# A change to a kernel

A Trainium2 kernel in raw Bass. Each change is traced through the code before it is run; then its result is given, and at the end why.

## The inputs

From the reference program:

~~~python
D_MODEL = 1024
BATCH = 1
SEQ = 2048
DEPTH = 1
DEC_BATCH = 8
DEC_SEQ = 4
PAST_LEN = 16384
PAGE_SIZE = 128
MIX_W = D_MODEL
H_GLA = 4
DV_GLA = MIX_W // 2 // H_GLA
DK_GLA = DV_GLA // 2
GLA_RANK = 16
GLA_TAU = 16.0
H_GDN = 4
DK_GDN = MIX_W // 2 // H_GDN
DV_GDN = DK_GDN
GDN_CONV_W = 4
D_FF = ((8 * D_MODEL // 3) + 127) // 128 * 128
FFN_CONV_W = 3
CHUNK = 32
EPS = 1e-6
GLA_QK = H_GLA * DK_GLA
GLA_V = H_GLA * DV_GLA
GDN_QK = H_GDN * DK_GDN
GDN_V = H_GDN * DV_GDN
GDN_CONV_C = 2 * GDN_QK + GDN_V
IN_SIZES = [GLA_QK, GLA_QK, GLA_V, GLA_V, GLA_RANK, GDN_CONV_C, GDN_V, H_GDN, H_GDN]
N_IN = sum(IN_SIZES)
IN_IDX = list(np.cumsum(IN_SIZES)[:-1].tolist())
kernel_name = "hymba_gla_gdn_convffn_step"
_drawn_inputs = setup_inputs
def setup_inputs(seed: int = 0) -> dict:
    key = jax.random.key(seed)
    ks = jax.random.split(key, 24)
    nrm = jax.random.normal
    f32 = jnp.float32
    dt_min, dt_max = 0.001, 0.1
    dt0 = jnp.exp(jax.random.uniform(ks[13], (DEPTH, H_GDN), f32) * (np.log(dt_max) - np.log(dt_min)) + np.log(dt_min))
    return {
        "x_prompt": nrm(ks[0], (BATCH, SEQ, D_MODEL), f32),
        "x_sample": nrm(ks[1], (DEC_BATCH, DEC_SEQ, D_MODEL), f32),
        "state_gla": 0.3 * nrm(ks[2], (DEPTH, DEC_BATCH, H_GLA, DK_GLA, DV_GLA), f32),
        "state_gdn": 0.1 * nrm(ks[3], (DEPTH, DEC_BATCH, H_GDN, DK_GDN, DV_GDN), f32),
        "state_gdn_conv": nrm(ks[4], (DEPTH, DEC_BATCH, GDN_CONV_W - 1, GDN_CONV_C), f32),
        "state_ffn_conv": nrm(ks[5], (DEPTH, DEC_BATCH, FFN_CONV_W - 1, 2 * D_FF), f32),
        "norm1_g": 1.0 + 0.02 * nrm(ks[6], (DEPTH, D_MODEL), f32),
        "w_in": nrm(ks[7], (DEPTH, D_MODEL, N_IN), f32) * D_MODEL ** -0.5,
        "gla_w_a2": nrm(ks[8], (DEPTH, GLA_RANK, GLA_QK), f32) * GLA_RANK ** -0.5,
        "gla_b_a": 0.1 * nrm(ks[9], (DEPTH, GLA_QK), f32),
        "gla_norm_g": 1.0 + 0.02 * nrm(ks[10], (DEPTH, DV_GLA), f32),
        "gdn_conv_w": nrm(ks[11], (DEPTH, GDN_CONV_W, GDN_CONV_C), f32) * GDN_CONV_W ** -0.5,
        "gdn_a_log": jnp.log(jax.random.uniform(ks[12], (DEPTH, H_GDN), f32, 1.0, 16.0)),
        "gdn_dt_bias": dt0 + jnp.log(-jnp.expm1(-dt0)),
        "gdn_norm_g": 1.0 + 0.02 * nrm(ks[14], (DEPTH, DV_GDN), f32),
        "w_out": nrm(ks[15], (DEPTH, MIX_W, D_MODEL), f32) * MIX_W ** -0.5,
        "norm2_g": 1.0 + 0.02 * nrm(ks[16], (DEPTH, D_MODEL), f32),
        "w_up": nrm(ks[17], (DEPTH, D_MODEL, 2 * D_FF), f32) * D_MODEL ** -0.5,
        "ffn_conv_w": nrm(ks[18], (DEPTH, FFN_CONV_W, 2 * D_FF), f32) * FFN_CONV_W ** -0.5,
        "w_down": nrm(ks[19], (DEPTH, D_FF, D_MODEL), f32) * D_FF ** -0.5,
        "norm_f_g": 1.0 + 0.02 * nrm(ks[20], (D_MODEL,), f32),
    }
def setup_inputs(seed=0):
    import zlib
    import numpy as np
    out = dict(_drawn_inputs(seed))
    spreads = {}
    factors = {'gla_norm_g': 6.229, 'gdn_norm_g': 7.196, 'norm2_g': 2.864, 'norm_f_g': 2.95}
    for name, (base, spread) in spreads.items():
        noise = np.random.default_rng([zlib.crc32(name.encode()), seed]).standard_normal(out[name].shape)
        drawn = base * np.exp(spread * noise) if base else spread * noise
        out[name] = __import__('jax').numpy.asarray(drawn.astype(out[name].dtype))
    for name, factor in factors.items():
        out[name] = (out[name] * factor).astype(out[name].dtype)
    return out
~~~

## The kernel

This version passes the check below. Parts that the changes do not touch are left out, as marked.

~~~python
import math
from contextlib import ExitStack
import concourse.bass as bass
from concourse import mybir
F32 = mybir.dt.float32
I32 = mybir.dt.int32
ALU = mybir.AluOpType
ACT = mybir.ActivationFunctionType
AX_X = mybir.AxisListType.X
D = 1024
T = 2048
NB, TS = 8, 4
S = NB * TS
C = 128
TILES = T // C
KT = D // C
# ... lines 17 to 20 left out
CT = QKV // C
# ... lines 22 to 25 left out
O_QA, O_VA, O_GA, O_LOW, O_QKV, O_Z, O_BETA, O_DEC = 0, 512, 1024, 1536, 1552, 3088, 3600, 3604
# ... lines 27 to 34 left out
DFF = 2816
FT = DFF // C
ALL = T + S
UB = 5
UW = ALL // UB
YT = TILES + 1
def mixers(nc, x_prompt, x_sample, state_gla, state_gdn, state_conv, norm1_g, w_in, w_a2, b_a,
           gla_g, conv_w, a_log, dt_bias, gdn_g, mix_t,
           gla_p, gdn_p, conv_p, gla_s, gdn_s, conv_s):
    with ExitStack() as ctx:
        def sb(name, shape, dt=F32):
            return ctx.enter_context(nc.sbuf_tensor(name, shape, dt))
        bank = [ctx.enter_context(nc.psum_tensor(f"mixer_bank{i}", [C, 512], F32)) for i in range(8)]
        w = sb("w_in_sb", [C, KT, NIN])
        ident = sb("ident", [C, C])
# ... lines 50 to 91 left out
        cv = sb("cv", [C, CT, C])
        th = sb("th", [C, CT, C])
# ... lines 94 to 121 left out
        mq_gla = after_w(8192, 2 * NB * S, 2, NB, S)
        mq_gdn = after_w(8704, H * NB * S, H, NB, S)
# ... lines 124 to 131 stand in the diff
        s_x_loaded = sem("x_loaded")
        s_masks_made = sem("masks_made")
# ... lines 134 to 152 left out
        s_tap = sem("tap")
# ... lines 154 to 247 left out
        def _(sp):
# ... lines 249 to 256 left out
            for p in range(3):
                cols = slice(p * 512, p * 512 + 512)
# ... lines 259 to 310 left out
        def _(gp):
# ... lines 312 to 351 left out
            def mixer(t, n, sample):
# ... lines 353 to 372 left out
                half = (len(levels) + 1) // 2
# ... lines 374 to 672 left out
                def fill(i, j):
                    for part in range(i, j):
                        project(m, part, C)
# ... lines 676 to 830 left out
                def fill(g):
                    if g == 0:
                        act.wait_ge(s_turned, 5 * n)
                        act.wait_ge(s_va_copied, n)
                        act.wait_ge(s_d_rel, n)
                        act.wait_ge(s_gates_silu, 2 * n)
                        act.wait_ge(s_gates_tanh, 3 * n)
                    evacuate(m, g, C)
# ... lines 839 to 851 left out
        def _(dve):
# ... lines 853 to 863 left out
            def mixer(t, n, sample, front):
# ... lines 865 to 940 left out
                for tap in (2, 3):
                    if tap:
                        dve.wait_ge(s_tap, 4 * t + tap)
                    for c in range(CT):
                        if sample:
                            src = cx[:, c, 0:NB * 7].rearrange("p (b i) -> p b i", b=NB)[:, :, tap:tap + TS]
                            dst = cv[:, c, 0:S].rearrange("p (b i) -> p b i", b=NB)
                        else:
                            src, dst = cx[:, c, tap:tap + C], cv[:, c, :]
# ... lines 950 to 971 left out
                half = (len(levels) + 1) // 2
# ... lines 973 to 1076 left out
                for a in range(len(levels)):
                    last = a == len(levels) - 1
# ... lines 1079 to 1109 left out
                dve.tensor_reduce(o_ss[0:N, 1, :], osq[1][0:N, :, :], AX_X, ALU.add).then_inc(s_o_summed, 1)
# ... lines 1111 to 1121 left out
                if sample:
# ... lines 1123 to 1136 left out
                    for pos in range(8):
# ... lines 1138 to 1140 left out
                        dve.tensor_tensor(hs_gla[r, h, 4 * q:4 * q + 4, :], hs_gla[r, h, 4 * q:4 * q + 4, :],
                                          heads(3 + pos % 2)[r], ALU.add).then_inc(s_sg_new, 1)
                    for pos in range(8):
                        h, q = divmod(pos, 2)
                        dve.wait_ge(s_sd_done, TILES + pos + 1)
                        dve.tensor_tensor(hs_gdn[:, h, 4 * q:4 * q + 4, :], hs_gdn[:, h, 4 * q:4 * q + 4, :],
                                          heads(pos % 2), ALU.add).then_inc(s_sd_new, 1)
# ... lines 1148 to 1159 left out
            with dve.Fori(1, TILES - 1) as t:
                later = dve.snap(t + 3)
                mixer(t, dve.snap(t + 1), False, (lambda: front_norm(later, C), lambda: front_out(later, C)))
            mixer(TILES - 1, TILES, False, (lambda: None, lambda: None))
            dve.tensor_copy(cx[:, :, 0:NB * 7].rearrange("p c (b i) -> p c b i", b=NB)[:, :, :, 0:3],
# ... lines 1165 to 1171 stand in the diff
        bank = [ctx.enter_context(nc.psum_tensor(f"out_bank{i}", [C, 512], F32)) for i in range(8)]
        wo = sb("wo", [C, KT, D])
        g2 = sb("g2", [C, KT])
        mx = [sb(f"mx{i}", [C, KT, C]) for i in range(2)]
        yn = [sb(f"yn{i}", [C, D]) for i in range(2)]
# ... lines 1177 to 1180 left out
        def sem(name):
            return ctx.enter_context(nc.semaphore(name))
        s_wo_loaded = sem("wo_loaded")
        s_x_in = sem("x_in")
# ... lines 1185 to 1193 left out
        s_y_lned = sem("y_lned")
        s_y_rsed = sem("y_rsed")
# ... lines 1196 to 1201 stand in the diff
        def _(sp):
            sp.dma_start(mx[0][:, :, :], mix_t.rearrange("(k p) n -> p k n", p=C)[:, :, 0:C])\
                .then_inc(s_mx_loaded[0], 16)
            for k in range(KT):
                sp.dma_start(wo[:, k, :], w_out[k * C:(k + 1) * C, :]).then_inc(s_wo_loaded, 16)
            sp.wait_ge(s_made_eps, 1)
            sp.dma_start(y[:, 0:TILES, :], x_prompt.rearrange("(t p) d -> p t d", p=C)).then_inc(s_x_in, 16)
            sp.dma_start(y[0:S, TILES, :], x_sample).then_inc(s_x_in, 16)
            sp.dma_start(g2[:, :], norm2_g.rearrange("(k p) -> p k", p=C), allow_slow_non_contiguous=True).then_inc(s_x_in, 16)
            sp.dma_start(stage[0:3, :], ffn_w).then_inc(s_cw_staged, 16)
            sp.dma_start(stage[3:19, :], state_ffn).then_inc(s_cw_staged, 16)
            src = mix_t.rearrange("(k p) n -> p k n", p=C)
            sp.dma_start(mx[1][:, :, :], src[:, :, C:2 * C]).then_inc(s_mx_loaded[1], 16)
            with sp.Fori(0, TILES // 2 - 1) as i:
                n = sp.snap(2 * i)
                sp.wait_ge(s_out_done, n + 1)
                sp.dma_start(mx[0][:, :, :], src[:, :, bass.ds((n + 2) * C, C)]).then_inc(s_mx_loaded[0], 16)
                sp.wait_ge(s_out_done, n + 2)
# ... lines 1220 to 1227 stand in the diff
                             pattern=[[-1, C]], channel_multiplier=1).then_inc(s_made_ident, 1)
        @block.tensor
        def _(pe):
# ... lines 1231 to 1239 left out
            def turn(t, p):
                pe.wait_ge(s_y_normed, t + 1)
                if not isinstance(t, int) or t >= 2:
                    pe.wait_ge(s_hn_kept, t - 1)
# ... lines 1244 to 1253 left out
            pe.wait_ge(s_wo_loaded, 16 * KT)
# ... lines 1255 to 1268 left out
        def _(act):
            def norm(n):
# ... lines 1271 to 1278 left out
                act.activation(y_rs[:, :], y_ln[:, :], ACT.Exp, scale=-0.5).then_inc(s_y_rsed, 1)
# ... lines 1280 to 1289 left out
        def _(dve):
            def tile(t, p, N):
                dve.wait_ge(s_out_done, t + 1)
                yt = y[:, bass.ds(t, 1), :]
                for e in range(2):
                    v = yt[:, :, e * 512:e * 512 + 512].rearrange("p t d -> p (t d)")
                    dve.tensor_tensor(v, v, bank[2 * p + e][:, :], ALU.add).then_inc(s_y_new, 1)
# ... lines 1297 to 1301 left out
            def keep(t, p, N):
                dve.wait_ge(s_y_turned, t + 1)
                for b in range(2):
                    x = dve.tensor_tensor(hn[:, 4 * b:4 * b + 4, bass.ds(t * C, N)],
                                          bank[4 + 2 * p + b][:, :].rearrange("p (k i) -> p k i", k=4)[:, :, 0:N],
                                          g2[:, 4 * b:4 * b + 4].unsqueeze(2).to_broadcast([C, 4, N]), ALU.mult)
                x.then_inc(s_hn_kept, 1)
            dve.memset(eps[:, :], EPS)
            dve.memset(y[:, TILES, :], 0.0).then_inc(s_made_eps, 1)
            dve.wait_ge(s_x_in, 48)
# ... lines 1312 to 1315 left out
            keep(1, 1, C)
            with dve.Fori(1, TILES // 2) as i:
                n = dve.snap(2 * i)
                tile(n + 1, 1, C)
                keep(n, 0, C)
# ... lines 1321 to 1351 stand in the diff
        s_mtanh = sem("mtanh")
        s_msilu = sem("msilu")
# ... lines 1354 to 1359 stand in the diff
        s_f_sq = sem("f_sq")
        s_f_rsed = sem("f_rsed")
        s_f_out = sem("f_out")
        s_y_stored = sem("y_stored")
# ... lines 1364 to 1399 stand in the diff
                sp.dma_start(ffn_p[r].rearrange("(f c) -> f c", c=C), tailt[:, r, :])\
                    .then_inc(s_tails_stored, 16)
            sp.dma_start(ffn_s.rearrange("r (f c) -> f r c", c=C), tailt[:, 2:, :])\
                .then_inc(s_tails_stored, 16)
            with sp.Fori(0, TILES) as t:
# ... lines 1405 to 1407 left out
            sp.wait_ge(s_f_out, YT)
            sp.dma_start(y_s, y[0:S, TILES, :]).then_inc(s_y_stored, 16)
            sp.wait_ge(s_y_stored, 16 * YT)
# ... lines 1411 to 1472 stand in the diff
                         bank[r][0:2 * FT, :].rearrange("p (r c) -> p r c", c=C))
# ... lines 1474 to 1480 stand in the diff
                    act.wait_ge(s_f_sq, t - 1)
                act.activation(act_[t % 2][0:N, 0:D], y[0:N, t, :], ACT.Square, accum_out=f_ss[0:N, t:t + 1])\
                    .then_inc(s_f_sq, 1)
            act.wait_ge(s_f_sq, YT)
            act.activation(f_ln[:, :], f_ss[:, :], ACT.Ln, scale=1.0 / D, bias=eps[:, :]).then_inc(s_f_sq, 1)
            act.wait_ge(s_f_sq, YT + 1)
# ... lines 1487 to 1569 stand in the diff
                N = S if t == TILES else C
                dve.scalar_tensor_tensor(out=y[0:N, t, :], in0=y[0:N, t, :], scalar=f_rs[0:N, t:t + 1],
                                         in1=gf[0:N, :], op0=ALU.mult, op1=ALU.mult).then_inc(s_f_out, 1)
def hybrid_layer(nc, x_prompt, x_sample, state_gla, state_gdn, state_gdn_conv, state_ffn_conv,
                 norm1_g, w_in, gla_w_a2, gla_b_a, gla_norm_g, gdn_conv_w, gdn_a_log, gdn_dt_bias,
                 gdn_norm_g, w_out, norm2_g, w_up, ffn_conv_w, w_down, norm_f_g,
# ... lines 1576 to 1582 stand in the diff
           norm1_g[0], w_in[0], gla_w_a2[0], gla_b_a[0], gla_norm_g[0], gdn_conv_w[0],
           gdn_a_log[0], gdn_dt_bias[0], gdn_norm_g[0], mix_t,
           gla_p[0, 0],
# ... lines 1586 to 1599 stand in the diff
        "gdn_dt_bias", "gdn_norm_g", "w_out", "norm2_g", "w_up", "ffn_conv_w", "w_down", "norm_f_g"]
_OUTS = [(1, T, D), (NB, TS, D), (1, 1, H, DKA, DV), (1, 1, H, DV, DV), (1, 1, 3, QKV),
         (1, 1, 2, 2 * DFF), (1, NB, H, DKA, DV), (1, NB, H, DV, DV), (1, NB, 3, QKV),
         (1, NB, 2, 2 * DFF)]
def kernel(**inputs):
    import numpy as _np
# ... lines 1606 to 1612 stand in the diff
        arrays[f"in_{name}_dram"] = a
        args.append(nc.dram_tensor(f"in_{name}_dram", a.shape, _mybir.dt.from_np(a.dtype),
                                   kind="ExternalInput").ap())
    for i, shape in enumerate(_OUTS):
        args.append(nc.dram_tensor(f"out_{i}_dram", shape, F32, kind="ExternalOutput").ap())
# ... lines 1618 to 1620 left out
~~~

## The check

Each version is built for the chip and then run in the instruction-level simulator with its race detector on. The run must end, and the outputs must be finite and agree with the reference within bounds. A version can fail by a data race, a semaphore race, a deadlock, NaN or inf, wrong values, a read of memory that it has not written, or a refusal by the build. The simulator fills memory that was never written with NaN and refuses most reads of bytes that still belong to an earlier tile.

## Change 1, to the kernel above

~~~diff
--- before.py
+++ after.py
@@ -124,8 +124,10 @@
         mw_gdn = after_w(9728, H * NB * S, H, NB, S)
         mk_gla = after_w(10752, NB * 2 * C, NB, 2 * C)
         mk_gdn = after_w(12800, NB * H * DV, NB, H, DV)
+        taken = []
         def sem(name):
-            return ctx.enter_context(nc.semaphore(name))
+            taken.append(ctx.enter_context(nc.semaphore(name)))
+            return taken[-1]
         s_w_loaded = sem("w_loaded")
         s_consts_loaded = sem("consts_loaded")
         s_taps_loaded = sem("taps_loaded")
@@ -1165,7 +1167,8 @@
                             cw[:, :, 4:28].rearrange("p c (b i) -> p c b i", b=NB))\
                 .then_inc(s_halo_kept, 1)
             mixer(TILES, TILES + 1, True, (lambda: None, lambda: None))
-def out_projection(nc, x_prompt, x_sample, w_out, norm2_g, ffn_w, state_ffn, mix_t, y, hn, cwt, ident):
+    return range(taken[0].num, taken[-1].num + 1)
+def out_projection(nc, x_prompt, x_sample, w_out, norm2_g, ffn_w, state_ffn, mix_t, hn_t, y, hn, cwt, ident, spent):
     with ExitStack() as ctx:
         def sb(name, shape, dt=F32):
             return ctx.enter_context(nc.sbuf_tensor(name, shape, dt))
@@ -1196,6 +1199,7 @@
         s_y_normed = sem("y_normed")
         s_y_turned = sem("y_turned")
         s_hn_kept = sem("hn_kept")
+        s_hn_stored = sem("hn_stored")
         block = ctx.enter_context(nc.Block())
         PER = 22
         @block.sync
@@ -1220,8 +1224,17 @@
                 sp.dma_start(mx[1][:, :, :], src[:, :, bass.ds((n + 3) * C, C)]).then_inc(s_mx_loaded[1], 16)
             sp.wait_ge(s_out_done, TILES - 1)
             sp.dma_start(mx[0][:, :, 0:S], src[:, :, T:T + S]).then_inc(s_mx_loaded[0], 16)
+            dst = hn_t.rearrange("(k p) n -> p k n", p=C)
+            with sp.Fori(0, TILES // 4) as i:
+                sp.wait_ge(s_hn_kept, sp.snap(4 * i + 4))
+                cols = bass.ds(i * 4 * C, 4 * C)
+                sp.dma_start(dst[:, :, cols], hn[:, :, cols]).then_inc(s_hn_stored, 16)
+            sp.wait_ge(s_hn_kept, YT)
+            sp.dma_start(dst[:, :, T:T + S], hn[:, :, T:T + S]).then_inc(s_hn_stored, 16)
+            sp.wait_ge(s_hn_stored, 16 * (TILES // 4 + 1))
         @block.gpsimd
         def _(gp):
+            gp.sem_clear(spent)
             gp.memset(ident[:, :], 0.0).then_inc(s_made_ident, 1)
             gp.wait_ge(s_made_ident, 1)
             gp.affine_select(out=ident[:, :], in_=ident[:, :], compare_op=ALU.not_equal, fill=1.0, base=0,
@@ -1321,31 +1334,54 @@
                 tile(n + 2, 0, C)
                 keep(n + 1, 1, C)
             keep(TILES, 0, S)
-def mlp(nc, w_up, w_down, norm_f_g, y, hn, cwt, ident, y_p, y_s, ffn_p, ffn_s):
+def mlp(nc, w_up, w_down, norm_f_g, hn_t, y, cwt, ident, y_p, y_s, ffn_p, ffn_s):
     with ExitStack() as ctx:
         def sb(name, shape, dt=F32):
             return ctx.enter_context(nc.sbuf_tensor(name, shape, dt))
+        PASSES = ((0, 2, 256, 0, 8), (T // 2, 3, 176, 8, 9))
+        J0 = (0, 2 * FT)
+        Q0 = (0, 16 * FT)
+        PW = T // 2 + S
+        HK = KT // 2
+        B11, B21, B22, T1, T2, T3, T4 = range(7)
+        S1, S2, S3, S4 = range(4)
         bank = [ctx.enter_context(nc.psum_tensor(f"mlp_bank{i}", [C, 512], F32)) for i in range(8)]
+        run_bank, p_bank, q_bank = bank[0:2], bank[2], bank[3]
+        xb = sb("xb", [C, 7, HK, 528])
         wu = [sb(f"wu{i}", [C, 2, KT, C]) for i in range(2)]
-        wd = sb("wd", [C, D])
-        raw = [sb(f"raw{e}", [C, 2 + T]) for e in range(2)]
-        raws = [sb(f"raws{e}", [C, NB, 2 + TS]) for e in range(2)]
+        ws = [sb(f"ws{i}", [C, 4, HK, C]) for i in range(2)]
+        wd = [sb(f"wd{i}", [C, D]) for i in range(2)]
+        raw = [[sb(f"raw{i}{e}", [C, 2 + PW]) for e in range(2)] for i in range(2)]
+        raws = [[sb(f"raws{i}{e}", [C, NB, 2 + TS]) for e in range(2)] for i in range(2)]
+        halo = sb("halo", [C, 2, FT, 2])
         cf = [sb(f"cf{i}", [C, 2, 19]) for i in range(2)]
-        cv = [sb(f"mcv{e}", [C, UW]) for e in range(2)]
-        th = sb("mth", [C, UW])
-        act_ = [sb(f"act{i}", [C, ALL]) for i in range(2)]
+        cv = [sb(f"mcv{e}", [C, 512]) for e in range(2)]
+        th = sb("mth", [C, 512])
+        act_ = [sb(f"act{i}", [C, PW]) for i in range(2)]
         tails = sb("tails", [C, 2 + 2 * NB, 2 * FT])
-        tailt = sb("tailt", [2 * FT, 2 + 2 * NB, C])
+        tailt = xb[:, :, :, :].rearrange("p b k n -> p (b k n)")[0:2 * FT, 0:(2 + 2 * NB) * C]\
+            .rearrange("p (r c) -> p r c", c=C)
         gf = wu[0][:, 0, :, :].rearrange("p k c -> p (k c)")
         f_ss, f_ln, f_rs = (sb(x, [C, YT]) for x in ("f_ss", "f_ln", "f_rs"))
         eps = sb("eps_mlp", [C, 1])
         def sem(name):
             return ctx.enter_context(nc.semaphore(name))
+        s_x_in = [sem(f"x_in_group{g}") for g in range(3)]
+        s_xt_made = sem("xt_made")
+        s_xt_step = sem("xt_step")
         s_wu_loaded = [sem("wu_loaded0"), sem("wu_loaded1")]
-        s_wd_loaded = sem("wd_loaded")
+        s_ws_step = sem("ws_step")
+        s_ws_made = sem("ws_made")
+        s_wd_loaded = [sem("wd_loaded0"), sem("wd_loaded1")]
         s_gf_loaded = sem("gf_loaded")
-        s_up_done = sem("up_done")
-        s_up_out = sem("up_out")
+        s_m1, s_m2, s_m3, s_m4, s_m5, s_m6, s_m7 = (sem(f"product{i}") for i in range(1, 8))
+        s_m1_out = sem("m1_out")
+        s_u2_out = sem("u2_out")
+        s_u3_out = sem("u3_out")
+        s_c21_out = sem("c21_out")
+        s_p_added = sem("p_added")
+        s_q1_added = sem("q1_added")
+        s_q2_added = sem("q2_added")
         s_cf_made = sem("cf_made")
         s_zeros_made = sem("zeros_made")
         s_mtap = sem("mtap")
@@ -1354,6 +1390,7 @@
         s_act_made = sem("act_made")
         s_down_done = sem("down_done")
         s_y_added = sem("y_added")
+        s_raws_made = sem("raws_made")
         s_tails_kept = sem("tails_kept")
         s_tails_turned = sem("tails_turned")
         s_tails_out = sem("tails_out")
@@ -1364,36 +1401,60 @@
         s_tails_stored = sem("tails_stored")
         s_gp_held_mlp = sem("gp_held_mlp")
         block = ctx.enter_context(nc.Block())
-        NG = 2 * UB
-        ND = 2 * YT
-        LAST = UW - S
-        def schedule(engine, up, down):
-            up(0, 0)
-            up(1, 1)
-            down(0, 0)
-            with engine.Fori(1, FT // 2) as i:
-                f = engine.snap(2 * i)
-                up(f, 0)
-                down(f - 1, 1)
-                up(f + 1, 1)
-                down(f, 0)
-            down(FT - 1, 1)
-        def later(f, k=1):
-            return not isinstance(f, int) or f >= k
+        END_J = 5 * FT
+        END_Q = 2 * YT * FT
+        def group(ps, f, j):
+            return J0[ps] + PASSES[ps][1] * f + j
+        def fixed(f, k):
+            return isinstance(f, int) and f < k
+        def two_before(ps, f):
+            if fixed(f, 2):
+                return 0 if ps == 0 else 2 * (FT - 1 + f)
+            return J0[ps] + PASSES[ps][1] * (f - 1)
         @block.sync
         def _(sp):
-            def up(f, p):
-                if later(f, 2):
-                    sp.wait_ge(s_up_done, NG * (f - 1))
+            def x_blocks(ps):
+                t0, G, N, _, _ = PASSES[ps]
+                src = hn_t.rearrange("(k p) n -> p k n", p=C)
+                if ps:
+                    sp.wait_ge(s_m3, J0[ps])
+                for g in range(G):
+                    for half, part, slot in ((0, 0, B11), (1, 0, B21), (0, 1, T3), (1, 1, B22)):
+                        c0 = t0 + 2 * N * g + N * part
+                        sp.dma_start(xb[:, slot, :, g * N:(g + 1) * N],
+                                     src[:, half * HK:(half + 1) * HK, c0:c0 + N]).then_inc(s_x_in[g], 16)
+            def up(ps, f, p):
+                if two_before(ps, f) is not 0:
+                    sp.wait_ge(s_m3, two_before(ps, f))
                 for e in range(2):
                     sp.dma_start(wu[p][:, e, :, :], w_up.rearrange("(k p) n -> p k n", p=C)
                                  [:, :, bass.ds(e * DFF + f * C, C)]).then_inc(s_wu_loaded[p], 16)
-            def down(f, p):
-                if later(f):
-                    sp.wait_ge(s_down_done, ND * f)
-                sp.dma_start(wd[:, :], w_down[bass.ds(f * C, C), :]).then_inc(s_wd_loaded, 16)
-            schedule(sp, up, down)
-            sp.wait_ge(s_up_done, NG * FT)
+            def down(ps, f, p):
+                ND = 2 * PASSES[ps][4]
+                if not fixed(f, 2):
+                    sp.wait_ge(s_down_done, Q0[ps] + ND * (f - 1))
+                elif ps:
+                    sp.wait_ge(s_down_done, 16 * (FT - 1 + f))
+                sp.dma_start(wd[p][:, :], w_down[bass.ds(f * C, C), :]).then_inc(s_wd_loaded[p], 16)
+            def loop(ps):
+                with sp.Fori(1, FT // 2) as i:
+                    f = sp.snap(2 * i)
+                    up(ps, f, 0)
+                    down(ps, f - 1, 1)
+                    up(ps, f + 1, 1)
+                    down(ps, f, 0)
+                down(ps, FT - 1, 1)
+            up(0, 0, 0)
+            x_blocks(0)
+            up(0, 1, 1)
+            down(0, 0, 0)
+            loop(0)
+            up(1, 0, 0)
+            x_blocks(1)
+            up(1, 1, 1)
+            down(1, 0, 0)
+            loop(1)
+            sp.wait_ge(s_m3, END_J)
             sp.dma_start(gf, norm_f_g.partition_broadcast(C)).then_inc(s_gf_loaded, 16)
             sp.wait_ge(s_tails_out, 3)
             for r in range(2):
@@ -1411,62 +1472,128 @@
             sp.wait_ge(s_tails_stored, 16 * 3)
         @block.tensor
         def _(pe):
-            def up(f, p):
-                pe.wait_ge(s_wu_loaded[p], 16 * (f - p) + 32)
-                for u in range(UB):
-                    for e in range(2):
-                        q = 2 * u + e
-                        if q >= 4 or later(f):
-                            pe.wait_ge(s_up_out, NG * f + q - 3)
-                        for k in range(KT):
-                            x = pe.matmul(bank[(q + 2 * p) % 4][:, 0:UW], wu[p][:, e, k, :], hn[:, k, u * UW:(u + 1) * UW],
-                                          start=(k == 0), stop=(k == KT - 1))
-                        x.then_inc(s_up_done, 1)
-            def down(f, p):
-                pe.wait_ge(s_act_made, UB * (f + 1))
-                pe.wait_ge(s_wd_loaded, 16 * (f + 1))
-                for t in range(YT):
-                    N = S if t == TILES else C
-                    for e in range(2):
-                        q = 2 * t + e
-                        if q >= 4 or later(f):
-                            pe.wait_ge(s_y_added, ND * f + q - 3)
-                        pe.matmul(bank[4 + (q + 2 * p) % 4][0:N, :], act_[p][:, t * C:t * C + N],
-                                  wd[:, e * 512:e * 512 + 512], start=True, stop=True)\
-                            .then_inc(s_down_done, 1)
-            schedule(pe, up, down)
-            pe.wait_ge(s_tails_kept, FT)
-            pe.wait_ge(s_y_added, ND * FT)
+            def product(out, left, slot, ps, g, first):
+                N = PASSES[ps][2]
+                for k in range(HK):
+                    x = pe.matmul(out[:, 0:N], left[:, k, :], xb[:, slot, k, g * N:(g + 1) * N],
+                                  start=first and k == 0, stop=k == HK - 1,
+                                  skip_group_check=not first)
+                return x
+            def m1(ps, f, p, g):
+                J = group(ps, f, g)
+                if not (fixed(f, 1) and ps == 0):
+                    pe.wait_ge(s_c21_out, J - 1)
+                if fixed(f, 1):
+                    pe.wait_ge(s_x_in[g], 64 * (1 + ps if g < 2 else 1))
+                product(run_bank[(p * ps + g) % 2], wu[p][:, 0, 0:HK, :], B11, ps, g, True).then_inc(s_m1, 1)
+            def up(ps, f, p, fill):
+                G = PASSES[ps][1]
+                pe.wait_ge(s_wu_loaded[p], 16 * (f - p) + 32 + 16 * FT * ps)
+                pe.wait_ge(s_ws_made, FT * ps + f + 1)
+                a12, a22 = wu[p][:, 0, HK:KT, :], wu[p][:, 1, HK:KT, :]
+                for g in range(G):
+                    J = group(ps, f, g)
+                    run = run_bank[(p * ps + g) % 2]
+                    if g == 0:
+                        m1(ps, f, p, g)
+                    if not (fixed(f, 1) and ps == 0 and g == 0):
+                        pe.wait_ge(s_p_added, J)
+                    product(p_bank, a12, B21, ps, g, True).then_inc(s_m2, 1)
+                    if fixed(f, 1):
+                        pe.wait_ge(s_xt_made, 2 * ps + g + 1)
+                    pe.wait_ge(s_m1_out, J + 1)
+                    product(run, ws[p][:, S2, :, :], T2, ps, g, False).then_inc(s_m6, 1)
+                    if not (fixed(f, 1) and ps == 0 and g == 0):
+                        pe.wait_ge(s_q2_added, J)
+                    product(q_bank, ws[p][:, S1, :, :], T1, ps, g, True).then_inc(s_m5, 1)
+                    pe.wait_ge(s_u2_out, J + 1)
+                    product(run, ws[p][:, S3, :, :], T3, ps, g, False).then_inc(s_m7, 1)
+                    if g + 1 < G:
+                        m1(ps, f, p, g + 1)
+                    else:
+                        fill()
+                    pe.wait_ge(s_u3_out, J + 1)
+                    product(run, a22, T4, ps, g, False).then_inc(s_m4, 1)
+                    pe.wait_ge(s_q1_added, J + 1)
+                    product(q_bank, ws[p][:, S4, :, :], B22, ps, g, False).then_inc(s_m3, 1)
+            def down(ps, f, p, first, last):
+                _, G, _, tile0, tiles = PASSES[ps]
+                if first == 0:
+                    pe.wait_ge(s_act_made, group(ps, f, G))
+                    pe.wait_ge(s_wd_loaded[p], 8 * (f - p) + 16 + 8 * FT * ps)
+                for q in range(first, min(last, 2 * tiles)):
+                    t, e = divmod(q, 2)
+                    N = S if tile0 + t == TILES else C
+                    n = Q0[ps] + 2 * tiles * f + q
+                    if not (fixed(f, 1) and ps == 0 and q < 4):
+                        pe.wait_ge(s_y_added, n - 3)
+                    pe.matmul(bank[4 + (q + 2 * p * ps) % 4][0:N, :], act_[p][:, t * C:t * C + N],
+                              wd[p][:, e * 512:e * 512 + 512], start=True, stop=True).then_inc(s_down_done, 1)
+            for ps in range(2):
+                up(ps, 0, 0, lambda: None)
+                up(ps, 1, 1, lambda: down(ps, 0, 0, 0, 2))
+                down(ps, 0, 0, 2, 18)
+                with pe.Fori(1, FT // 2) as i:
+                    f = pe.snap(2 * i)
+                    up(ps, f, 0, lambda: down(ps, f - 1, 1, 0, 2))
+                    down(ps, f - 1, 1, 2, 18)
+                    up(ps, f + 1, 1, lambda: down(ps, f, 0, 0, 2))
+                    down(ps, f, 0, 2, 18)
+                down(ps, FT - 1, 1, 0, 18)
+            pe.wait_ge(s_tails_kept, 2 * FT)
+            pe.wait_ge(s_y_added, END_Q)
             for r in range(2 + 2 * NB):
                 b, c = divmod(r, 6)
-                if r % 6 == 0:
-                    pe.wait_ge(s_up_out, NG * FT)
                 x = pe.transpose(bank[b + c // 4 * 4][0:2 * FT, c % 4 * C:c % 4 * C + C], tails[:, r, :],
                                  ident[:, :])
                 if c == 5:
                     x.then_inc(s_tails_turned, 1)
         @block.scalar
         def _(act):
-            def up(f, p):
-                for u in range(UB):
-                    for e in range(2):
-                        q = 2 * u + e
-                        act.wait_ge(s_up_done, NG * f + q + 1)
-                        if later(f):
-                            act.wait_ge(s_act_made, UB * (f - 1) + min(u + 2, UB))
-                            if u == UB - 1:
-                                act.wait_ge(s_tails_kept, f)
-                        n = LAST if u == UB - 1 else UW
-                        x = act.copy(raw[e][:, 2 + u * UW:2 + u * UW + n], bank[(q + 2 * p) % 4][:, 0:n])
-                        if u == UB - 1:
-                            x = act.copy(raws[e][:, :, 2:2 + TS],
-                                         bank[(q + 2 * p) % 4][:, n:UW].rearrange("p (b i) -> p b i", b=NB))
-                        x.then_inc(s_up_out, 1)
-                    act.wait_ge(s_mtap, 6 * (UB * f + u) + 3)
-                    if u or later(f):
-                        act.wait_ge(s_act_made, UB * f + u)
-                    act.activation(th[:, :], cv[0][:, :], ACT.Tanh, scale=0.5).then_inc(s_mtanh, 1)
-            schedule(act, up, lambda f, p: None)
+            def m1_out(ps, f, p, g):
+                N = PASSES[ps][2]
+                c0 = 2 + 2 * N * g
+                J = group(ps, f, g)
+                if g == 0 and two_before(ps, f) is not 0:
+                    act.wait_ge(s_act_made, two_before(ps, f))
+                    act.wait_ge(s_tails_kept, FT * ps + f - 1)
+                act.wait_ge(s_m1, J + 1)
+                act.copy(raw[p][0][:, c0:c0 + N], run_bank[(p * ps + g) % 2][:, 0:N]).then_inc(s_m1_out, 1)
+            def tanh(ps, f, g):
+                n = 2 * PASSES[ps][2]
+                J = group(ps, f, g)
+                act.wait_ge(s_mtap, 6 * J + 3)
+                if not (fixed(f, 1) and ps == 0 and g == 0):
+                    act.wait_ge(s_act_made, J)
+                act.activation(th[:, 0:n], cv[0][:, 0:n], ACT.Tanh, scale=0.5).then_inc(s_mtanh, 1)
+            def up(ps, f, p):
+                _, G, N, _, _ = PASSES[ps]
+                for g in range(G):
+                    J = group(ps, f, g)
+                    run = run_bank[(p * ps + g) % 2]
+                    c0 = 2 + 2 * N * g
+                    if g == 0:
+                        m1_out(ps, f, p, 0)
+                        if not fixed(f, 1):
+                            tanh(ps, f - 1, G - 1)
+                    act.wait_ge(s_m6, J + 1)
+                    act.copy(raw[p][0][:, c0 + N:c0 + 2 * N], run[:, 0:N]).then_inc(s_u2_out, 1)
+                    act.wait_ge(s_m7, J + 1)
+                    act.copy(raw[p][1][:, c0 + N:c0 + 2 * N], run[:, 0:N]).then_inc(s_u3_out, 1)
+                    if g + 1 < G:
+                        m1_out(ps, f, p, g + 1)
+                    act.wait_ge(s_m4, J + 1)
+                    act.copy(raw[p][1][:, c0:c0 + N], run[:, 0:N]).then_inc(s_c21_out, 1)
+                    if g + 1 < G:
+                        tanh(ps, f, g)
+            for ps in range(2):
+                up(ps, 0, 0)
+                up(ps, 1, 1)
+                with act.Fori(1, FT // 2) as i:
+                    f = act.snap(2 * i)
+                    up(ps, f, 0)
+                    up(ps, f + 1, 1)
+                tanh(ps, FT - 1, PASSES[ps][1] - 1)
             for r in range(3):
                 act.wait_ge(s_tails_turned, r + 1)
                 act.copy(tailt[:, 6 * r:6 * r + 4, :],
@@ -1474,7 +1601,7 @@
                 act.copy(tailt[:, 6 * r + 4:6 * r + 6, :],
                          bank[r + 4][0:2 * FT, 0:2 * C].rearrange("p (r c) -> p r c", c=C))\
                     .then_inc(s_tails_out, 1)
-            act.wait_ge(s_y_added, ND * FT)
+            act.wait_ge(s_y_added, END_Q)
             for t in range(YT):
                 N = S if t == TILES else C
                 if t >= 2:
@@ -1487,83 +1614,195 @@
             act.activation(f_rs[:, :], f_ln[:, :], ACT.Exp, scale=-0.5).then_inc(s_f_rsed, 1)
         @block.gpsimd
         def _(gp):
-            def up(f, p):
-                if later(f, 2):
-                    gp.wait_ge(s_act_made, UB * (f - 1))
+            def x_sums(ps):
+                _, G, N, _, _ = PASSES[ps]
+                for g in range(G):
+                    b = [xb[:, i, :, g * N:(g + 1) * N] for i in range(7)]
+                    step = 3 * (2 * ps + g)
+                    gp.wait_ge(s_x_in[g], 64 * (1 + ps if g < 2 else 1))
+                    gp.tensor_tensor(b[T1], b[T3], b[B11], ALU.subtract).then_inc(s_xt_step, 1)
+                    gp.wait_ge(s_xt_step, step + 1)
+                    gp.tensor_tensor(b[T2], b[B22], b[T1], ALU.subtract).then_inc(s_xt_step, 1)
+                    gp.tensor_tensor(b[T3], b[B22], b[T3], ALU.subtract).then_inc(s_xt_step, 1)
+                    gp.wait_ge(s_xt_step, step + 3)
+                    gp.tensor_tensor(b[T4], b[B21], b[T2], ALU.subtract).then_inc(s_xt_made, 1)
+            def weight_sums(ps, f, p):
+                gp.wait_ge(s_wu_loaded[p], 16 * (f - p) + 32 + 16 * FT * ps)
+                if two_before(ps, f) is not 0:
+                    gp.wait_ge(s_m3, two_before(ps, f))
+                step = 3 * (FT * ps + f)
+                a11, a12 = wu[p][:, 0, 0:HK, :], wu[p][:, 0, HK:KT, :]
+                a21, a22 = wu[p][:, 1, 0:HK, :], wu[p][:, 1, HK:KT, :]
+                s = [ws[p][:, i, :, :] for i in range(4)]
+                gp.tensor_tensor(s[S1], a21, a22, ALU.add).then_inc(s_ws_step, 1)
+                gp.tensor_tensor(s[S3], a11, a21, ALU.subtract).then_inc(s_ws_step, 1)
+                gp.wait_ge(s_ws_step, step + 2)
+                gp.tensor_tensor(s[S2], s[S1], a11, ALU.subtract).then_inc(s_ws_step, 1)
+                gp.wait_ge(s_ws_step, step + 3)
+                gp.tensor_tensor(s[S4], a12, s[S2], ALU.subtract).then_inc(s_ws_made, 1)
+            def taps(ps, f, p):
+                if two_before(ps, f) is not 0:
+                    gp.wait_ge(s_act_made, two_before(ps, f))
+                    gp.wait_ge(s_tails_kept, FT * ps + f - 1)
+                F = FT * ps + f
                 gp.sem_inc(s_gp_held_mlp, 1)
                 gp.tensor_copy(cf[p][:, 0:1, :], cwt[:, bass.ds(f, 1), :])
                 gp.tensor_copy(cf[p][:, 1:2, :], cwt[:, bass.ds(f + FT, 1), :]).then_inc(s_cf_made, 1)
-                gp.wait_ge(s_cf_made, 2 * f + 1)
-                if later(f):
-                    gp.wait_ge(s_act_made, UB * f)
+                gp.wait_ge(s_cf_made, 2 * F + 1)
                 gp.sem_inc(s_gp_held_mlp, 1)
                 for e in range(2):
-                    x = gp.tensor_copy(raws[e][:, :, 0:2], cf[p][:, e, 3:19].rearrange("p (b r) -> p b r", b=NB))
+                    if ps:
+                        gp.tensor_copy(raw[p][e][:, 0:2].unsqueeze(1), halo[:, e, bass.ds(f, 1), :])
+                    x = gp.tensor_copy(raws[p][e][:, :, 0:2], cf[p][:, e, 3:19].rearrange("p (b r) -> p b r", b=NB))
                 x.then_inc(s_cf_made, 1)
-                gp.wait_ge(s_up_out, NG * (f + 1))
+            def keep(ps, f, p):
+                G = PASSES[ps][1]
+                J = group(ps, f, G)
+                gp.wait_ge(s_q2_added, J)
+                gp.wait_ge(s_c21_out, J)
+                gp.sem_inc(s_gp_held_mlp, 1)
+                if ps == 0:
+                    for e in range(2):
+                        x = gp.tensor_copy(halo[:, e, bass.ds(f, 1), :], raw[p][e][:, T // 2:T // 2 + 2].unsqueeze(1))
+                    x.then_inc(s_tails_kept, 1)
+                    return
+                for e in range(2):
+                    x = gp.tensor_copy(raws[p][e][:, :, 2:2 + TS],
+                                       raw[p][e][:, 2 + T // 2:2 + PW].rearrange("p (b i) -> p b i", b=NB))
+                x.then_inc(s_raws_made, 1)
+                gp.wait_ge(s_raws_made, f + 1)
                 gp.sem_inc(s_gp_held_mlp, 1)
                 for e in range(2):
                     c = slice(e * FT, e * FT + FT)
-                    gp.tensor_copy(tails[:, 0:2, c][:, :, bass.ds(f, 1)], raw[e][:, T:T + 2].unsqueeze(2))
+                    gp.tensor_copy(tails[:, 0:2, c][:, :, bass.ds(f, 1)], raw[p][e][:, T // 2:T // 2 + 2].unsqueeze(2))
                     x = gp.tensor_copy(tails[:, 2:, c][:, :, bass.ds(f, 1)]
                                        .rearrange("p (b r) o -> p b (r o)", b=NB),
-                                       raws[e][:, :, TS:TS + 2])
+                                       raws[p][e][:, :, TS:TS + 2])
                 x.then_inc(s_tails_kept, 1)
-            schedule(gp, up, lambda f, p: None)
+            def step(ps, f, p):
+                if not fixed(f, 1):
+                    taps(ps, f, p)
+                weight_sums(ps, f + 1, 1 - p)
+                keep(ps, f, p)
+            for ps in range(2):
+                taps(ps, 0, 0)
+                weight_sums(ps, 0, 0)
+                x_sums(ps)
+                step(ps, 0, 0)
+                step(ps, 1, 1)
+                with gp.Fori(1, FT // 2 - 1) as i:
+                    f = gp.snap(2 * i)
+                    step(ps, f, 0)
+                    step(ps, f + 1, 1)
+                step(ps, FT - 2, 0)
+                taps(ps, FT - 1, 1)
+                keep(ps, FT - 1, 1)
         @block.vector
         def _(dve):
-            def up(f, p):
-                dve.wait_ge(s_cf_made, 2 * (f + 1))
-                for u in range(UB):
-                    last = u == UB - 1
-                    n = LAST if last else UW
-                    c0 = u * UW
-                    for e in range(2):
-                        dve.wait_ge(s_up_out, NG * f + 2 * u + e + 1)
-                        for tap in range(3):
-                            if tap:
-                                dve.wait_ge(s_mtap, 6 * (UB * f + u) + 3 * e + tap)
-                            elif e == 0 and (u or later(f)):
-                                dve.wait_ge(s_act_made, UB * f + u)
-                            w = cf[p][:, e, tap:tap + 1]
-                            parts = [(cv[e][:, 0:n], raw[e][:, c0 + tap:c0 + tap + n])]
-                            if last:
-                                parts.append((cv[e][:, n:UW].rearrange("p (b i) -> p b i", b=NB),
-                                              raws[e][:, :, tap:tap + TS]))
-                            for dst, src in parts:
-                                if tap == 0:
-                                    x = dve.tensor_scalar(dst, src, w, None, ALU.mult)
-                                else:
-                                    x = dve.scalar_tensor_tensor(out=dst, in0=src, scalar=w, in1=dst,
-                                                                 op0=ALU.mult, op1=ALU.add)
-                            x.then_inc(s_mtap, 1)
-                    dve.wait_ge(s_mtanh, UB * f + u + 1)
-                    dve.scalar_tensor_tensor(out=cv[0][:, :], in0=th[:, :], scalar=1.0, in1=cv[0][:, :],
-                                             op0=ALU.add, op1=ALU.mult).then_inc(s_msilu, 1)
-                    dve.wait_ge(s_msilu, UB * f + u + 1)
-                    dve.wait_ge(s_mtap, 6 * (UB * f + u + 1))
-                    if later(f, 2):
-                        dve.wait_ge(s_down_done, ND * (f - 1))
-                    dve.scalar_tensor_tensor(out=act_[p][:, c0:c0 + UW], in0=cv[0][:, :], scalar=0.5,
-                                             in1=cv[1][:, :], op0=ALU.mult, op1=ALU.mult)\
-                        .then_inc(s_act_made, 1)
-            def down(f, p):
-                for t in range(YT):
-                    N = S if t == TILES else C
+            def add(ps, f, p, g):
+                N = PASSES[ps][2]
+                J = group(ps, f, g)
+                c0 = 2 + 2 * N * g
+                dve.wait_ge(s_m2, J + 1)
+                dve.wait_ge(s_m1_out, J + 1)
+                v = raw[p][0][:, c0:c0 + N]
+                dve.tensor_tensor(v, v, p_bank[:, 0:N], ALU.add).then_inc(s_p_added, 1)
+                dve.wait_ge(s_m5, J + 1)
+                dve.wait_ge(s_u3_out, J + 1)
+                v = raw[p][1][:, c0 + N:c0 + 2 * N]
+                dve.tensor_tensor(v, v, q_bank[:, 0:N], ALU.add).then_inc(s_q1_added, 1)
+                dve.wait_ge(s_m3, J + 1)
+                dve.wait_ge(s_u2_out, J + 1)
+                v = raw[p][0][:, c0 + N:c0 + 2 * N]
+                dve.tensor_tensor(v, v, q_bank[:, 0:N], ALU.add).then_inc(s_q2_added, 1)
+            def conv(ps, f, p, g):
+                _, G, N, _, _ = PASSES[ps]
+                J = group(ps, f, g)
+                c0 = 2 * N * g
+                sample = ps == 1 and g == G - 1
+                n = 2 * N - S if sample else 2 * N
+                if g == 0:
+                    dve.wait_ge(s_cf_made, 2 * (FT * ps + f + 1))
+                dve.wait_ge(s_q2_added, J + 1)
+                if sample:
+                    dve.wait_ge(s_raws_made, f + 1)
+                for e in range(2):
+                    if e:
+                        dve.wait_ge(s_c21_out, J + 1)
+                    for tap in range(3):
+                        if tap:
+                            dve.wait_ge(s_mtap, 6 * J + 3 * e + tap)
+                        elif e == 0 and not (fixed(f, 1) and ps == 0 and g == 0):
+                            dve.wait_ge(s_act_made, J)
+                        w = cf[p][:, e, tap:tap + 1]
+                        parts = [(cv[e][:, 0:n], raw[p][e][:, c0 + tap:c0 + tap + n])]
+                        if sample:
+                            parts.append((cv[e][:, n:n + S].rearrange("p (b i) -> p b i", b=NB),
+                                          raws[p][e][:, :, tap:tap + TS]))
+                        for dst, src in parts:
+                            if tap == 0:
+                                x = dve.tensor_scalar(dst, src, w, None, ALU.mult)
+                            else:
+                                x = dve.scalar_tensor_tensor(out=dst, in0=src, scalar=w, in1=dst,
+                                                             op0=ALU.mult, op1=ALU.add)
+                        x.then_inc(s_mtap, 1)
+                dve.wait_ge(s_mtanh, J + 1)
+                dve.scalar_tensor_tensor(out=cv[0][:, 0:2 * N], in0=th[:, 0:2 * N], scalar=1.0,
+                                         in1=cv[0][:, 0:2 * N], op0=ALU.add, op1=ALU.mult).then_inc(s_msilu, 1)
+                dve.wait_ge(s_msilu, J + 1)
+                dve.wait_ge(s_mtap, 6 * (J + 1))
+                if g == 0:
+                    ND = 2 * PASSES[ps][4]
+                    if not fixed(f, 2):
+                        dve.wait_ge(s_down_done, Q0[ps] + ND * (f - 1))
+                    elif ps:
+                        dve.wait_ge(s_down_done, 16 * (FT - 1 + f))
+                dve.scalar_tensor_tensor(out=act_[p][:, c0:c0 + 2 * N], in0=cv[0][:, 0:2 * N], scalar=0.5,
+                                         in1=cv[1][:, 0:2 * N], op0=ALU.mult, op1=ALU.mult)\
+                    .then_inc(s_act_made, 1)
+            def up(ps, f, p):
+                G = PASSES[ps][1]
+                for g in range(G):
+                    add(ps, f, p, g)
+                    if g + 1 < G:
+                        conv(ps, f, p, g)
+            def last_conv(ps, f, p):
+                conv(ps, f, p, PASSES[ps][1] - 1)
+            def down(ps, f, p):
+                _, _, _, tile0, tiles = PASSES[ps]
+                for t in range(tiles):
+                    N = S if tile0 + t == TILES else C
                     for e in range(2):
                         q = 2 * t + e
-                        dve.wait_ge(s_down_done, ND * f + q + 1)
-                        if q == 0 and later(f):
-                            dve.wait_ge(s_y_added, ND * f)
-                        v = y[0:N, t, e * 512:e * 512 + 512]
-                        dve.tensor_tensor(v, v, bank[4 + (q + 2 * p) % 4][0:N, :], ALU.add).then_inc(s_y_added, 1)
+                        n = Q0[ps] + 2 * tiles * f
+                        dve.wait_ge(s_down_done, n + q + 1)
+                        if q == 0 and not (fixed(f, 1) and ps == 0):
+                            dve.wait_ge(s_y_added, n)
+                        v = y[0:N, tile0 + t, e * 512:e * 512 + 512]
+                        dve.tensor_tensor(v, v, bank[4 + (q + 2 * p * ps) % 4][0:N, :], ALU.add)\
+                            .then_inc(s_y_added, 1)
             dve.memset(eps[:, :], EPS)
             dve.memset(f_ss[:, :], 1.0)
-            for e in range(2):
-                x = dve.memset(raw[e][:, 0:2], 0.0)
+            for i in range(2):
+                for e in range(2):
+                    x = dve.memset(raw[i][e][:, 0:2], 0.0)
             x.then_inc(s_zeros_made, 1)
             dve.wait_ge(s_zeros_made, 1)
-            schedule(dve, up, down)
+            for ps in range(2):
+                up(ps, 0, 0)
+                last_conv(ps, 0, 0)
+                up(ps, 1, 1)
+                down(ps, 0, 0)
+                last_conv(ps, 1, 1)
+                with dve.Fori(1, FT // 2) as i:
+                    f = dve.snap(2 * i)
+                    up(ps, f, 0)
+                    down(ps, f - 1, 1)
+                    last_conv(ps, f, 0)
+                    up(ps, f + 1, 1)
+                    down(ps, f, 0)
+                    last_conv(ps, f + 1, 1)
+                down(ps, FT - 1, 1)
             dve.wait_ge(s_f_rsed, 1)
             dve.wait_ge(s_gf_loaded, 16)
             for t in range(YT):
@@ -1576,7 +1815,7 @@
                  y_p, y_s, gla_p, gdn_p, conv_p, ffn_p, gla_s, gdn_s, conv_s, ffn_s):
     mix_t = nc.dram_tensor("mix_t", (D, T + S), F32, kind="Internal").ap()
     xp, xs = x_prompt[0], x_sample.rearrange("b t d -> (b t) d")
-    mixers(nc, xp, xs,
+    spent = mixers(nc, xp, xs,
            state_gla[0].rearrange("b h k v -> h k b v"),
            state_gdn[0].rearrange("b h k v -> h k b v"),
            state_gdn_conv[0].rearrange("b r c -> (b r) c"),
@@ -1586,14 +1825,15 @@
            gdn_p[0, 0].rearrange("h k v -> k h v"), conv_p[0, 0],
            gla_s[0].rearrange("b h k v -> h k b v"),
            gdn_s[0].rearrange("b h k v -> h k b v"), conv_s[0])
+    hn_t = nc.dram_tensor("hn_t", (D, T + S), F32, kind="Internal").ap()
     with ExitStack() as ctx:
         y = ctx.enter_context(nc.sbuf_tensor("y", [C, YT, D], F32))
-        hn = ctx.enter_context(nc.sbuf_tensor("hn", [C, KT, ALL], F32))
         cwt = ctx.enter_context(nc.sbuf_tensor("cwt", [C, 2 * FT, 19], F32))
         ident = ctx.enter_context(nc.sbuf_tensor("ident_mlp", [C, C], F32))
-        out_projection(nc, xp, xs, w_out[0], norm2_g[0], ffn_conv_w[0],
-                       state_ffn_conv[0].rearrange("b r c -> (b r) c"), mix_t, y, hn, cwt, ident)
-        mlp(nc, w_up[0], w_down[0], norm_f_g, y, hn, cwt, ident, y_p[0],
+        with nc.sbuf_tensor("hn", [C, KT, ALL], F32) as hn:
+            out_projection(nc, xp, xs, w_out[0], norm2_g[0], ffn_conv_w[0],
+                           state_ffn_conv[0].rearrange("b r c -> (b r) c"), mix_t, hn_t, y, hn, cwt, ident, spent)
+        mlp(nc, w_up[0], w_down[0], norm_f_g, hn_t, y, cwt, ident, y_p[0],
             y_s.rearrange("b t d -> (b t) d"), ffn_p[0, 0], ffn_s[0].rearrange("b r c -> (b r) c"))
 _INS = ["x_prompt", "x_sample", "state_gla", "state_gdn", "state_gdn_conv", "state_ffn_conv",
         "norm1_g", "w_in", "gla_w_a2", "gla_b_a", "gla_norm_g", "gdn_conv_w", "gdn_a_log",
@@ -1606,7 +1846,7 @@
     import concourse.bacc as _bacc
     from concourse import mybir as _mybir
     from concourse.bass_utils import run_bass_kernel_spmd as _run
-    nc = _bacc.Bacc("TRN2", target_bir_lowering=False, num_devices=1)
+    nc = _bacc.Bacc("TRN2", target_bir_lowering=False, num_devices=1, dynamic_dma_scratch_size=1024)
     arrays, args = {}, []
     for name in _INS:
         a = _np.ascontiguousarray(inputs[name])
~~~

### Trace

1. Hunks in order.
- Mixers collect `taken` and return a `range`.
- `out_projection` gains `hn_t`, `spent`, `s_hn_stored`, hn stores on sync and `gp.sem_clear(spent)`.
- `mlp` loses `hn` and gains `xb`, `ws`, `halo`, doubled `wd`, `raw` and `raws`, about twenty more semaphores, and `tailt` as a view of `xb`. Banks 0,1 are `run_bank`, 2 `p_bank`, 3 `q_bank`, 4-7 down.
- Every engine's `up`/`down` becomes two passes of seven products per group.
- `hybrid_layer` scopes `hn`; `Bacc` gets `dynamic_dma_scratch_size=1024`.

2. Is the algebra right? Slots start as B11, B21, T3=B12, B22. The code forms T1=B12-B11, T2=B22-T1, T3=B22-B12, T4=B21-T2; S1=a21+a22, S2=S1-a11, S3=a11-a21, S4=a12-S2. The run bank holds a11B11, then +S2T2 (U2), +S3T3 (U3), +a22T4. With T4 negated against the Winograd form, the last is C21. C11 = M1+M2 (`p_bank`), C22 = U3+S1T1, C12 = U2+S1T1+S4B22. Destinations: raw[0] c0 = C11, raw[0] c0+N = C12, raw[1] c0+N = C22, raw[1] c0 = C21. All four agree.

3. PSUM bits. Only `first and k == 0` starts. Each open accumulation has a bank alone (run, p, q), so no start clears another's bits. The other products run with start False onto set bits, and add. Reads between products are synchronised, which the Trainium skill's PSUM page allows.

4. Run bank rotation. Pass 0: g%2 gives 0,1,0,1. Pass 1: (p+g)%2 gives 0,1,0 then 1,0,1. J=43 has bank 1, J=44 bank 0. M1 of J waits `s_c21_out` J-1, so group J-2 has left the bank. M6 waits `s_m1_out` J+1, M7 `s_u2_out`, M4 `s_u3_out`. `p_bank`: M2 waits `s_p_added` J. `q_bank`: M5 waits `s_q2_added` J; M3 waits `s_q1_added` J+1. No bank is shared by two engines at once.

5. Columns. Pass 0: 2 groups of 512 = 1024. Pass 1: 3 of 352 = 1056 = 1024+32, and 3*176 = 528 fits `xb`. Last group: c0=704, n=320, 704+320=1024, sample columns at raw 1026:1058, the width 2+PW. The halo is raw 1024:1026, tokens 1022 and 1023. Pass 0 reads zeros in 0:2; pass 1's `taps` writes the halo there. Its `s_tails_kept` wait for f=0 is 21, which covers halo 0; the act wait covers the buffer.

6. Weight reuse. `two_before`: pass 0 f=2 gives 2; pass 1 f=0 gives 42 (f=20 ended), f=1 gives 44, f=2 gives 47. These are exact. `s_wu_loaded` for f=0 is 32, f=2 64, pass 1 +352 = 11 loads of 32. Gpsimd's reads of `wu` precede `s_ws_made`, which PE awaits before the m3 that lets sync overwrite. `ws` is rewritten after the same m3 count. `wd`: f=0 needs 16, f=2 32, pass 1 +176; overwrite waits 16*(f-1), pass 1 f=0 336. In `loop(1)` the first `down(1, f-1)` is a register with f-1=1 and waits 352+0: f=21 done, correct.

7. `xb` reuse. `x_blocks(1)` waits m3 44, all of pass 0. The four DMAs per group total 64, and waits are 64, 128 or 64 for g=2. Could a pass 1 increment meet a pass 0 wait? It follows m3=44, which follows those waits. `x_sums`: T2 waits step+1, T3 in place follows T1's finished read, T4 waits step+3. Steps 0,3,6,9,12 match three increments each; `s_xt_made` 1..5 matches `2*ps+g+1`.

8. Same-engine hazards on vector. `conv` waits `s_q2_added` J+1, the last of three adds on a FIFO queue; e=1 waits `s_c21_out`. The taps keep `s_mtap` waits, and cv[0] tap 0 waits `s_act_made` J. `th` is rewritten only after `s_act_made` J. `act_` at g=0 waits the down of f-2: f=2 gives 16, pass 1 f=0 gives 336. `add` waits both the product and the ACT copy before each in-place add.

9. Raw buffers. ACT's first copy of f waits `s_act_made` through f-2 and `s_tails_kept` f-1 (+22). `keep` waits J = all groups for q2 and c21, and `s_raws_made` f+1 precedes the tails. The last conv waits `s_raws_made` f+1 before reading raws, whose WAR is covered by `taps`.

10. Deadlock, first trips. PE up(0), then up(1): M1 J=2 needs c21 1; ws_made 2 comes from `weight_sums(1)`, before keep(0). ACT copies M1 of J=2, then tanh J=1; vector's last_conv(0) awaits mtanh 2, then up(1). The fill in up(1) needs act_made 2, supplied by last_conv(0). PE down q=4 needs y_added 1, and vector reaches down(0) after up(1), whose m3 came before PE's q=2. Middle f=2: the fill needs last_conv(1), which follows down(0); PE finished down(0) before up(2). Pass 1: last_conv(0) needs keep(0), which needs wu of f=1, released at m3 44 and loaded after `x_blocks(1)`. No cycle. End: tanh(FT-1) is issued after the loop and the last down follows it.

11. Gpsimd trips. step(0), step(1), loop f=2..19, step(20), then taps and keep of 21. Each ws is made once; `s_cf_made` 2(F+1) matches.

12. Down banks: 16%4=0 in pass 0; 18%4=2 is offset by 2*p*ps; 352%4=0. Vector uses the same formula. END_Q = 352+396 = 748, END_J = 44+66 = 110.

13. Tail. `tailt` covers 2304 floats of 14784 in `xb` on 44 partitions. PE waits y_added 748, hence every act_made, c21_out and p_added, so banks 0,1,2,4,5,6 are free; that covers the removed `s_up_out` wait. `gf` overwrites wu[0] after m3 110. Squares use 1024 of 1056 columns.

14. hn store. `s_hn_kept` 4i+4 covers tiles through 4i+3; 17 covers the sample; sync waits 80 = 5 stores. The block ends only then, so mlp's buffers may take the bytes of `hn`.

15. Space, bytes: y, cwt, ident 73488; xb 59136; wu 16384; ws 16384; wd 8192; raw 16928; raws 768; halo 352; cf 304; cv 4096; th 2048; act 8448; tails 3168; small 208. Total 209904, below about 208 KiB even with the full scratch, about 2,900 bytes spare; small padding fits. The smaller scratch only adds room. Whether a gpsimd DMA in omitted lines needs that scratch is not visible.

16. `sem_clear(spent)`. Could out_projection own a number in `spent`? The allocator is not shown. The earlier kernel ran later blocks from zero counts with no visible clear, which suggests fresh numbers there, though it does not prove it. If mlp gets recycled numbers, the clear precedes it across the block's end. Whether the range holds another owner's number is unseen.

17. Weighing: no printed line yields a fault. The riskiest new access is the overwriting of `xb` and `raw` between passes, closed by `sp.wait_ge(s_m3, J0[ps])` and by `two_before` with `s_tails_kept`. The remaining doubt is the semaphore clear and recycling. The forecast is a pass.

Verdict before the run: it passes the check (chance of passing: 82 in 100).

### Result

The version passed the check. It also gave the right result on a Trainium2 chip.

## Why change 1 passed

A near version deadlocked:

~~~text
DeadlockException: Deadlock detected!
simulate(): machine quiescent with 25 timeline(s) still parked — deadlock:
  The program has branches, so an instruction said to be still to come may never run.
  Core 0: PL is stuck at I-6283 (TensorTensor, kernel.py:1623): x_in_group2 (Sem233) is 64 and must be >= 128. Everything found on this core that adds to it has run; SP I-4248 (DMACopy, kernel.py:1424) is the last in program order.
  Core 0: DVE is stuck at I-7129 (EventSemaphore, just before kernel.py:1742): cf_made (Sem211) is 44 and must be >= 46. PL I-6293 (TensorCo
~~~

From that version to this one:

~~~diff
--- before.py
+++ after.py
@@ -1485,5 +1485,5 @@
                     pe.wait_ge(s_c21_out, J - 1)
                 if fixed(f, 1):
-                    pe.wait_ge(s_x_in[g], 64 * (1 + ps))
+                    pe.wait_ge(s_x_in[g], 64 * (1 + ps if g < 2 else 1))
                 product(run_bank[(p * ps + g) % 2], wu[p][:, 0, 0:HK, :], B11, ps, g, True).then_inc(s_m1, 1)
             def up(ps, f, p, fill):
@@ -1620,5 +1620,5 @@
                     b = [xb[:, i, :, g * N:(g + 1) * N] for i in range(7)]
                     step = 3 * (2 * ps + g)
-                    gp.wait_ge(s_x_in[g], 64 * (1 + ps))
+                    gp.wait_ge(s_x_in[g], 64 * (1 + ps if g < 2 else 1))
                     gp.tensor_tensor(b[T1], b[T3], b[B11], ALU.subtract).then_inc(s_xt_step, 1)
                     gp.wait_ge(s_xt_step, step + 1)
@@ -1681,8 +1681,10 @@
                 x.then_inc(s_tails_kept, 1)
             def step(ps, f, p):
-                taps(ps, f, p)
+                if not fixed(f, 1):
+                    taps(ps, f, p)
                 weight_sums(ps, f + 1, 1 - p)
                 keep(ps, f, p)
             for ps in range(2):
+                taps(ps, 0, 0)
                 weight_sums(ps, 0, 0)
                 x_sums(ps)
~~~

The easiest thing to break is the third column group, which only pass 1 has. `PASSES` gives 2 groups in pass 0 and 3 in pass 1. `x_blocks` issues four DMAs per group, each `.then_inc(s_x_in[g], 16)`. Groups 0 and 1 therefore reach 64, then 128. Group 2 is loaded once and ends at 64. The line `64 * (1 + ps if g < 2 else 1)` asks for exactly those counts, on PE in `m1` and on gpsimd in `x_sums`.

The near version waits for `64 * (1 + ps)`, which is 128 for group 2 in pass 1. Its message says so: "x_in_group2 (Sem233) is 64 and must be >= 128", with everything that adds to it already run. That TensorTensor on PL is in `x_sums(1)`. There `taps(1, 0, 0)` stood behind `x_sums`, so `cf_made` stayed at 2 * 22 = 44, while vector's `conv` needs 2 * (22 + 0 + 1) = 46. DVE is thus a follower. Moving `taps` ahead would lift that count but leave the wait for 128 unmet; that mix was not run.

The rule, that a wait must not exceed the increments the program can issue, follows from the code and the message. The reuses of `xb`, `wu`, `ws` and `raw` hold by `two_before`, `sp.wait_ge(s_m3, J0[ps])` and the `s_tails_kept` waits; those of `wd` and `act_` hold by the `s_down_done` waits.

The trace in hindsight. Step 7 decided the place that broke the near version: four DMAs total 64 per group, and the waits are "64, 128 or 64 for g=2". It did not spell out that group 2 is loaded only in pass 1, and step 17 ranked the reuse of `xb` and `raw` as riskier. The deadlock walk in step 10 covers pass 1 without returning to that wait. The space total in step 15 recounts to 209904 bytes, about 2,900 below about 212,800. Step 16 rested on an allocator that is not shown, and step 15 left open whether omitted gpsimd DMAs need scratch. The simulator pass and the right result on the chip settle both doubts for this program.

To carry over. When a kernel is split into passes with different group counts, count each per-group semaphore's increments pass by pass and compare them with every wait. A group that exists only in the later pass has no increments from the earlier one.
